# A change to a kernel

A Trainium2 kernel in raw Bass. Each change is traced through the code before it is run; then its result is given, and at the end why.

## The inputs

From the reference program:

~~~python
D_MODEL = 1024
BATCH = 1
SEQ = 512
DEPTH = 1
HEAD_DIM = 64
HEADS_PER_GROUP = 4
DILATION_GROUPS = ((128, 1), (512, 4), (2048, 16))
N_GROUPS = len(DILATION_GROUPS)
N_ATTN_HEADS = N_GROUPS * HEADS_PER_GROUP
ATTN_WIDTH = N_ATTN_HEADS * HEAD_DIM
ATTN_OUT_WIDTH = HEADS_PER_GROUP * HEAD_DIM
QUERY_BLOCK = 128
CONV_WIDTH = D_MODEL // 2
CONV_KERNEL = 31
N_BRANCHES = 2
SPLIT_POINTS = (ATTN_WIDTH, 2 * ATTN_WIDTH, 3 * ATTN_WIDTH, 3 * ATTN_WIDTH + 2 * CONV_WIDTH)
IN_COLS = 3 * ATTN_WIDTH + 2 * CONV_WIDTH + N_BRANCHES * D_MODEL
N_BUCKETS = 32
MAX_DISTANCE = 2048
N_EXPERTS = 16
N_EXPERT_GROUPS = 4
EXPERTS_PER_GROUP = N_EXPERTS // N_EXPERT_GROUPS
TOP_K = 2
D_FF_EXPERT = D_MODEL
MOE_BLOCK = 128
ALPHA = (2 * DEPTH) ** 0.25
BETA = (8 * DEPTH) ** -0.25
LN_EPS = 1e-5
kernel_name = "hybrid_dilated_attn_conformer_grouped_moe_deepnorm"
_drawn_inputs = setup_inputs
def setup_inputs(seed: int = 0) -> dict:
    key = jax.random.key(seed)
    ks = jax.random.split(key, 18)
    f32 = jnp.float32
    def nrm(k, shape, fan_in, scale=1.0):
        return jax.random.normal(k, shape, f32) * (scale * fan_in ** -0.5)
    def gain(k, shape):
        return 1.0 + 0.02 * jax.random.normal(k, shape, f32)
    def small(k, shape):
        return 0.02 * jax.random.normal(k, shape, f32)
    x = jax.random.normal(ks[0], (BATCH, SEQ, D_MODEL), f32)
    w_in = nrm(ks[1], (DEPTH, D_MODEL, IN_COLS), D_MODEL)
    w_in = w_in.at[..., 2 * ATTN_WIDTH:3 * ATTN_WIDTH].multiply(BETA)
    return {
        "x": x,
        "w_in": w_in,
        "w_attn_out": nrm(ks[2], (DEPTH, ATTN_OUT_WIDTH, D_MODEL), ATTN_OUT_WIDTH),
        "w_conv_out": nrm(ks[3], (DEPTH, CONV_WIDTH, D_MODEL), CONV_WIDTH),
        "w_o": nrm(ks[4], (DEPTH, D_MODEL, D_MODEL), D_MODEL, BETA),
        "conv_w": nrm(ks[5], (DEPTH, CONV_KERNEL, CONV_WIDTH), CONV_KERNEL),
        "conv_b": small(ks[6], (DEPTH, CONV_WIDTH)),
        "conv_ln_g": gain(ks[7], (DEPTH, CONV_WIDTH)),
        "conv_ln_b": small(ks[8], (DEPTH, CONV_WIDTH)),
        "ln_mix_g": gain(ks[9], (DEPTH, D_MODEL)),
        "ln_mix_b": small(ks[10], (DEPTH, D_MODEL)),
        "expert_w_gate_up": nrm(ks[11], (DEPTH, N_EXPERTS, D_MODEL, 2 * D_FF_EXPERT), D_MODEL, BETA),
        "expert_w_down": nrm(ks[12], (DEPTH, N_EXPERTS, D_FF_EXPERT, D_MODEL), D_FF_EXPERT, BETA),
        "ln_ffn_g": gain(ks[13], (DEPTH, D_MODEL)),
        "ln_ffn_b": small(ks[14], (DEPTH, D_MODEL)),
        "router_w": nrm(ks[15], (D_MODEL, N_EXPERTS), D_MODEL),
        "rel_bias": 0.5 * jax.random.normal(ks[16], (N_BUCKETS, N_ATTN_HEADS), f32),
    }
def setup_inputs(seed=0):
    import zlib
    import numpy as np
    out = dict(_drawn_inputs(seed))
    spreads = {}
    factors = {'conv_b': 6.404,
     'conv_ln_g': 25.363,
     'conv_ln_b': 64.631,
     'ln_ffn_g': 20.876,
     'ln_ffn_b': 21.752,
     'rel_bias': 20.761,
     'ln_mix_b': 2.702,
     'w_attn_out': 3.86}
    for name, (base, spread) in spreads.items():
        noise = np.random.default_rng([zlib.crc32(name.encode()), seed]).standard_normal(out[name].shape)
        drawn = base * np.exp(spread * noise) if base else spread * noise
        out[name] = __import__('jax').numpy.asarray(drawn.astype(out[name].dtype))
    for name, factor in factors.items():
        out[name] = (out[name] * factor).astype(out[name].dtype)
    return out
~~~

## The kernel

This version passes the check below. Parts that the changes do not touch are left out, as marked.

~~~python
from contextlib import ExitStack
import math
import numpy as np
import concourse.bass as bass
from concourse import mybir
F32 = mybir.dt.float32
F32R = mybir.dt.float32r
I32 = mybir.dt.int32
ALU = mybir.AluOpType
ACT = mybir.ActivationFunctionType
AX = mybir.AxisListType
P = 128
D = 1024
S = 512
NT = S // P
KT = D // P
HD = 64
# ... lines 18 to 20 left out
GW = HPG * HD
# ... lines 22 to 24 left out
TAPS = 31
NBUCKET = 32
MAXDIST = 2048
NE = 16
EG = 4
FF = D
ALPHA = 2.0 ** 0.25
# ... lines 32 to 34 left out
CH = 2048
CC = CH // KT
RM, HM = 3, 2
RE = 16
GU, DN = 8, 4
TAB = 32
MAXOV = TAB - 1 - NE
HALF = P // 2
# ... lines 43 to 79 stand in the diff
    for half in range(2):
        out += [("in", u0 + half * CC), ("in", u0 + CW + half * CC)]
# ... lines 82 to 90 left out
NM = len(CHUNKS)
# ... lines 92 to 116 left out
    plan, at = {}, 0
# ... lines 118 to 129 left out
def build(nc, x, w_in, w_attn_out, w_conv_out, w_o, conv_w, conv_b, conv_ln_g, conv_ln_b,
# ... lines 131 to 133 left out
    with ctx:
        base = (nc.sbuf_base + 63) // 64 * 64
        KB = 1024
        def at(name, shape, dt, kb):
            return nc.alloc_sbuf_tensor_at(name, shape, dt, offset=base + int(kb * KB)).ap()
        def sem(name):
            return ctx.enter_context(nc.semaphore(name))
# ... lines 141 to 147 left out
        x1 = at("x1", [P, NT, D], F32, 88)
# ... lines 149 to 158 left out
        xt = at("xt", [P, NT, D], F32, 144)
# ... lines 160 to 168 left out
        csil = at("csil", [P, 2, S], F32, 128)
        RAW_KB = (184.5, 160, 168.5, 176.5, 152, 40, 48, 32, 56, 72, 64, 80, 0, 8, 16, 24)
        raw_e = [at(f"raw_e{s}", [P, CH], F32, RAW_KB[s]) for s in range(RE)]
        xe = [at(f"xe{s}", [P, D], F32, (104, 108)[s]) for s in range(2)]
# ... lines 173 to 188 stand in the diff
        small = [194.5]
        def tiny(name, shape, dt=F32):
            n = int(np.prod(shape[1:])) * 4
            t = at(name, shape, dt, small[0])
            small[0] += (n + 31) // 32 * 32 / KB
            return t
        ident = tiny("ident", [P, P])
# ... lines 196 to 226 left out
        gb = tiny("gb", [P, 2, KT])
# ... lines 228 to 235 left out
        rows = tiny("rows", [P, NT, 2, 2], I32)
        etf = tiny("etf", [P, TAB + 1])
        eti = tiny("eti", [P, TAB + 1], I32)
        idf = tiny("idf", [P, 2])
        idz = tiny("idz", [P, 2])
        gidx = tiny("gidx", [P, 1], I32)
        sidx = tiny("sidx", [P, 1], I32)
        empty = tiny("empty", [P, 2 * TAB], I32)
        slots = tiny("slots", [P, 2 * TAB], I32)
        rwg = tiny("rwg", [P, KT, NE])
        lsT = at("lsT", [HPG, NG, S], F32, 112)
        lsR = at("lsR", [STACK, NG, S], F32R, 104)
        pairs_r = at("pairs_r", [STACK, 2, P], F32R, 110)
        mxT = at("mxT", [HPG, S], F32, 118)
        assert base + small[0] * KB <= nc.sbuf_usable_end, small
# ... lines 251 to 257 stand in the diff
        raw_in_m = [sem(f"raw_in_m{s}") for s in range(RM)]
        SHARED = {5: 1, 6: 2, 7: 0}
        raw_in = [raw_in_m[SHARED[s]] if s in SHARED else sem(f"raw_in{s}") for s in range(RE)]
        M_USES = [len(range(SHARED[s], NM, RM)) if s in SHARED else 0 for s in range(RE)]
        front_in, front_hi, front_lo = sem("front_in"), sem("front_hi"), sem("front_lo")
        hi_ready, lo_ready = sem("hi_ready"), sem("lo_ready")
        chunk_used = sem("chunk_used")
# ... lines 265 to 277 left out
        att_t, pt_evac, att_o, o_evac = sem("att_t"), sem("pt_evac"), sem("att_o"), sem("o_evac")
        ln_den, lse_ready, lse_T, mixv, mix_exp, mix_F, mixc, aT_sum, aT_hi, aT_ready = (
            sem(n) for n in ("ln_den", "lse_ready", "lse_T", "mixv", "mix_exp", "mix_F", "mixc", "aT_sum", "aT_hi",
                             "aT_ready"))
        cT_done, cstat, cnorm, cb_T, c_silu, c_hi, c_ready = (
# ... lines 283 to 290 stand in the diff
        ln1_scaled, ln1_gain = sem("ln1_scaled"), sem("ln1_gain")
        rwv, rw_sum, nmr_ready = sem("rwv"), sem("rw_sum"), sem("nmr_ready")
        row_T, row_sb, x1n_out = (sem(n) for n in ("row_T", "row_sb", "x1n_out"))
        fin_w, fin_0, fin_last = sem("fin_w"), sem("fin_0"), sem("fin_last")
        pool_set, lnf_in = sem("pool_set"), sem("lnf_in")
        idv, sel_blk, idx_mm = (sem(n) for n in ("idv", "sel_blk", "idx_mm"))
        xe_in = [sem(f"xe_in{s}") for s in range(2)]
        xe_late, second, xe_T, xt_ready = (sem(n) for n in ("xe_late", "second", "xe_T", "xt_ready"))
        silu_done, he_ready, he_T, hT_ready = (sem(n) for n in ("silu_done", "he_ready", "he_T", "hT_ready"))
        yc_ready, ye_ready, y_late, ye_free = (sem(n) for n in ("yc_ready", "ye_ready", "y_late", "ye_free"))
# ... lines 301 to 304 left out
        fin_s, fin_a, fv, fin_ready, lgv, crstd, lrstd, frstd, csd, lsd, fsd = (
            sem(n) for n in ("fin_s", "fin_a", "fv", "fin_ready", "lgv", "crstd", "lrstd", "frstd", "csd", "lsd", "fsd"))
        out_st = sem("out_st")
        win_v = w_in.rearrange("a (k p) c -> p (a k) c", p=P)
        wco_v = w_conv_out.rearrange("a (k p) c -> p (a k) c", p=P)
# ... lines 310 to 319 stand in the diff
            kind, c = CHUNKS[n]
# ... lines 321 to 329 left out
        def in_tiles(tile, n):
# ... lines 331 to 338 stand in the diff
            def fetch(slot, src):
                dst = raw_e[slot]
# ... lines 341 to 352 stand in the diff
            sp.dma_start(ident, c_square[0]).then_inc(sq_in, 16)
            for t in range(NT):
                sp.dma_start(xt[:, t], x_v[:, t]).then_inc(token_in[t], 16)
            for n in range(NM):
# ... lines 357 to 368 left out
                dst, src = in_tiles(raw_m[n % RM], n), mixer_source(n)
                if n == 0:
                    sp.dma_start(dst[:, 0:FRONT], src[:, 0:FRONT]).then_inc(front_in, 16)
                    dst, src = dst[:, FRONT:], src[:, FRONT:]
# ... lines 373 to 379 left out
            sp.wait_ge(wo_used, 3)
            for slot in (8, 9):
                fetch(slot, early[slot])
            sp.wait_ge(wo_done, NT)
# ... lines 384 to 412 stand in the diff
            sp.wait_ge(y_out[0], FIXED // 2 * 16)
            sp.wait_ge(y_out[1], FIXED // 2 * 16)
            sp.wait_ge(y_late, (nblk - FIXED + 1) * 16)
            sp.wait_ge(second, 32)
# ... lines 417 to 426 left out
        def _(pool):
# ... lines 428 to 467 left out
            def fetch_rows(dst, index, table, done):
                pool.indirect_dma_start(dst, None, table, bass.IndirectOffsetOnAxis(index, 0),
                                        bounds_check=S - 1, oob_is_err=False).then_inc(done, 16)
            def store_rows(index, src, done):
                pool.indirect_dma_start(yd, bass.IndirectOffsetOnAxis(index, 0), src, None,
                                        bounds_check=2 * S - 1, oob_is_err=False).then_inc(done, 16)
            def gather(i):
# ... lines 475 to 483 stand in the diff
                store_rows(slots[0:n, 2 * i + 1:2 * i + 2], ye[i % 2][0:n], y_out[i % 2])
                if i == WIDE:
                    store_rows(slots[0:HALF, 2 * SECOND + 1:2 * SECOND + 2], ye2, second)
# ... lines 487 to 489 left out
            fetch_rows(xe[1], gidx, x1n, xe_in[1])
            pool.wait_ge(slots_clear, 16)
            pool.wait_ge(dest_ready, 1)
            for t in range(NT):
# ... lines 494 to 506 stand in the diff
                scatter(i - 1)
            scatter(FIXED - 2)
            pool.wait_ge(tables, 1)
            nblk = pool.value_load(eti[0:1, TAB:TAB + 1], min_val=0, max_val=MAXOV) + NE
# ... lines 511 to 521 left out
            with pool.Fori(FIXED, nblk) as i:
                pool.wait_ge(xe_T, i)
                pool.sem_inc(steps_begun, 1)
# ... lines 525 to 531 stand in the diff
            pool.wait_ge(residual, 1)
# ... lines 533 to 541 left out
        def _(pe):
# ... lines 543 to 814 left out
            for t in range(NT - 1):
                rest = NT - 1 - t
                mm = pe.matmul(ps[:, 1, (t + 1) * NE:NT * NE].rearrange("p (t e) -> p t e", e=NE), ones,
                               sel[:, t].unsqueeze(1).to_broadcast([P, rest, NE]), start=False, stop=(rest == 1),
                               skip_group_check=True)
# ... lines 820 to 823 left out
            n0 = slots_of(0)
            def pick_rows(pair):
# ... lines 826 to 830 left out
                for k in (2 * pair, 2 * pair + 1):
                    for t in range(NT):
                        mm = pe.matmul(ps[:, 6 + pair % 2, k % 2 * P:k % 2 * P + n0], x1[:, t, k * P:(k + 1) * P],
                                       pe_sel[:, 0, t, 0:n0], start=(t == 0), stop=(t == NT - 1))
                mm.then_inc(row_T, 1)
            def lookup():
                pe.wait_ge(sel_blk, 2)
# ... lines 838 to 909 stand in the diff
                pick_rows(0)
                pick_rows(1)
                lookup()
                for c in range(GU):
                    if c == 1:
                        pick_rows(2)
# ... lines 916 to 973 stand in the diff
                act.wait_ge(raw_in_m[n % RM], 16 * (n // RM + 1))
# ... lines 975 to 1125 left out
            act.activation(warm, cst[:, 36:37], ACT.Exp)
            act.wait_ge(rv, NT + 2)
# ... lines 1128 to 1204 stand in the diff
                    act.wait_ge(token_in[t + 1], 32)
                    act.activation(yt[t + 1][:, 0], yt[t + 1][:, 0], ACT.Copy, scale=gwt[:, 0, t + 1:t + 2]
# ... lines 1207 to 1213 left out
        def _(dve):
# ... lines 1215 to 1467 left out
            def gate_weights():
                link(dve.tensor_tensor(c4[:, 6], c4[:, 4], c4[:, 5], ALU.add))
                link(dve.reciprocal(c4[:, 6], c4[:, 6]))
                link(dve.tensor_tensor(gwt, c4[:, 4:6], c4[:, 6:7].to_broadcast([P, 2, NT]), ALU.mult))
# ... lines 1472 to 1520 left out
            def block_table():
                at_ = iota[:, 0:TAB].unsqueeze(2).to_broadcast([P, TAB, NE])
# ... lines 1523 to 1532 left out
            def select(i):
                for t in range(NT):
                    ins = dve.tensor_scalar(pe_sel[:, i, t], iota, rank[:, t, i:i + 1], sel[:, t, i:i + 1],
                                            ALU.is_equal, ALU.mult)
                ins.then_inc(sel_blk, 1)
            def indices():
# ... lines 1539 to 1544 left out
                dve.wait_ge(idv, 3)
# ... lines 1546 to 1590 stand in the diff
            indices()
# ... lines 1592 to 1624 stand in the diff
                dve.wait_ge(token_in[t], 32)
                if t == 0:
                    dve.scalar_tensor_tensor(o, yt[t][:, 0], gwt[:, 0, t:t + 1], x1[:, t], ALU.mult, ALU.add
# ... lines 1628 to 1650 left out
    for place, at in enumerate(BY_PLACE):
# ... lines 1652 to 1682 left out
def kernel(**inputs):
# ... lines 1684 to 1689 left out
    for name, a in [(n, inputs[n]) for n in _INS] + [("c_square", sq), ("c_bucket", tb), ("ln_mix_columns", columns)]:
        a = np.ascontiguousarray(a)
        arrays[f"in_{name}"] = a
        args.append(nc.dram_tensor(f"in_{name}", a.shape, mybir.dt.from_np(a.dtype), kind="ExternalInput").ap())
    args.append(nc.dram_tensor("out_0", (1, S, D), F32, kind="ExternalOutput").ap())
# ... lines 1695 to 1697 left out
~~~

## The check

Each version is built for the chip and then run in the instruction-level simulator with its race detector on. The run must end, and the outputs must be finite and agree with the reference within bounds. A version can fail by a data race, a semaphore race, a deadlock, NaN or inf, wrong values, a read of memory that it has not written, or a refusal by the build. The simulator fills memory that was never written with NaN and refuses most reads of bytes that still belong to an earlier tile. The race detector takes semaphore waits and drains, with what follows from them, as order. Queue order serves between TensorE's matmuls and transposes, except in the row-tile case below; on another engine it does not order a compute instruction's write after an earlier compute instruction's read, whatever the distance. It also counts as data races, when nothing orders them, two engines on one PSUM bank and 32-partition quadrant, reads included; two matmuls from different row tiles of one tiling mode into one bank and quadrant; and two Pool instructions in which different Q7 cores both read or both write the same 16 partitions, the cores being counted from each operand's start partition. A wait on an engine's compute instruction covers its earlier compute instructions. Most reads of SBUF or PSUM bytes last written under another tensor's name are refused, padding included.

## Change 1, to the kernel above

~~~diff
--- before.py
+++ after.py
@@ -43,37 +43,41 @@
 STRIP = 32
 STACK = 32 + HPG
 FRONT = KT // 2
-WIDE = 10
-FULL = 6
-PARTS = ((0, 3), (0, 3), (0, 2), (0, 3), (0, 2), (0, 1), (1, 0), (0, 3),
-         (0, 3), (0, 1), (1, 2), (0, 1), (0, 3), (0, 3), (0, 2), (0, 2))
-BY_PLACE = (0, 1, WIDE, FULL, 3, 7, 8, 12, 13, 2, 4, 14, 15, 5, 9, 11)
+SHARE = (2, 3, 1, 1, 1, 4, 2, 6, 1, 3, 3, 3, 3, 3, 2, 2)
+WIDE = 7
+BY_PLACE = (0, 1, WIDE, 5, 9, 10, 11, 12, 13, 6, 14, 15, 2, 3, 4, 8)
 FIXED = NE - 1
 SECOND = TAB - 1
 SKIP = 8 * S
-def block_parts(i):
-    return PARTS[i] if isinstance(i, int) else PARTS[FIXED]
+STEPS = [(i, half) for i in range(FIXED) for half in ((None,) if SHARE[i] <= 3 else (0, 1))]
+EXTRA = len(STEPS) - FIXED
+def strips_of(i):
+    return SHARE[i] if isinstance(i, int) else SHARE[FIXED]
 def slots_of(i):
-    full, strips = block_parts(i)
-    return P * full + STRIP * strips
+    return STRIP * strips_of(i)
+def banks_of(j):
+    if not isinstance(j, int):
+        return SHARE[FIXED]
+    i, half = STEPS[j]
+    return SHARE[i] if half is None else SHARE[i] // 2
+def gate_bank(j):
+    return 0 if isinstance(j, int) and j == 0 else 3
+def gates(half):
+    return GU if half is None else GU // 2
+def downs(half):
+    return DN if half is None else DN // 2
 def chunk_places():
-    gate, down, at = {}, {}, 0
-    for i in range(FIXED):
-        gate[i], at = at, at + GU
-        if i > 0 and i - 1 not in down:
-            down[i - 1], at = at, at + DN
-        if i == WIDE - 1:
-            down[i], at = at, at + DN
+    gate, down, at = [], [], 0
+    for j, (i, half) in enumerate(STEPS):
+        gate.append(at)
+        at += gates(half)
+        if j > 0:
+            down.append(at)
+            at += downs(STEPS[j - 1][1])
     return gate, down, at
 GATE_AT, DOWN_AT, STATIC = chunk_places()
-def gate_place(i):
-    return GATE_AT[i] if isinstance(i, int) and i < FIXED else i * 12 + (STATIC - 12 * FIXED)
-def down_place(i):
-    return DOWN_AT[i] if isinstance(i, int) and i in DOWN_AT else i * 12 + (STATIC - 12 * FIXED + 12 + GU)
-def down_bank(i):
-    if not isinstance(i, int):
-        return 3
-    return 2 if i == WIDE else 4 if FULL - 2 <= i <= FULL else 3
+SPLIT = {GATE_AT[j] + c for j, (_, half) in enumerate(STEPS) if half is not None for c in range(gates(half))}
+LATE = STATIC - 12 * FIXED
 def mixer_chunks():
     q0, k0, v0, u0, g0 = 0, AW, 2 * AW, 3 * AW, 3 * AW + 2 * CW
     out = []
@@ -173,16 +177,13 @@
         xe2 = at("xe2", [HALF, D], F32, 112)
         ye2 = at("ye2", [HALF, D], F32, 112)
         ye = [at(f"ye{s}", [P, D], F32, (116, 120)[s]) for s in range(2)]
-        xt_full = at("xt_full", [P, KT, P], F32, 124)
         pe_sel = at("pe_sel", [P, 2, NT, P], F32, 128)
-        he_full = at("he_full", [P, FF], F32, 128)
         wide = at("wide", [P, TAB, NE], F32, 132)
         wide2 = at("wide2", [P, TAB, NE], F32, 134)
         x1T = [at("x1T0", [P, D], F32, 128), at("x1T1", [P, D], F32, 132)]
-        hT_full = at("hT_full", [P, KT, P], F32, 132)
         strip = at("strip", [P, 3, 512], F32, 136)
         hT = at("hT", [P, 3, 4, 2, STRIP], F32, 142)
-        xt_strip = [at(f"xt_strip{s}", [P, KT, 3 * STRIP], F32, (145, 148)[s]) for s in range(2)]
+        xt_strip = [at(f"xt_strip{s}", [P, KT * (3, 6)[s] * STRIP], F32, (145, 124)[s]) for s in range(2)]
         yt = [at(f"yt{t}", [P, 2, D], F32, (0, 8, 16, 24)[t]) for t in range(NT)]
         ot = [at(f"ot{t}", [P, D], F32, 32 + 4 * t) for t in range(NT)]
         lnf = at("lnf", [P, 2, D], F32, RAW_KB[6])
@@ -251,7 +252,6 @@
         ps = ctx.enter_context(nc.psum_tensor("ps", [P, 8, S], F32)).ap()
         grow = nc.dram_tensor("grow", [HPG, NG, GTW], F32).ap()
         gtab = nc.dram_tensor("gtab", [NG * HPG, P, GTW], F32).ap()
-        x1d = nc.dram_tensor("x1d", [S, D], F32).ap()
         x1n = nc.dram_tensor("x1n", [S, D], F32).ap()
         yd = nc.dram_tensor("yd", [2 * S, D], F32).ap()
         slotd = nc.dram_tensor("slotd", [P * TAB, 2], I32).ap()
@@ -283,8 +283,8 @@
             sem(n) for n in ("cT_done", "cstat", "cnorm", "cb_T", "c_silu", "c_hi", "c_ready"))
         sig1, sig0 = sem("sig1"), sem("sig0")
         mcv, mga, merged_sum, m_hi, m_ready = (sem(n) for n in ("mcv", "mga", "merged_sum", "m_hi", "m_ready"))
-        xr_in, wo_done, wo_used, lnv, x1_ready, x1_out = (
-            sem(n) for n in ("xr_in", "wo_done", "wo_used", "lnv", "x1_ready", "x1_out"))
+        xr_in, wo_done, wo_used, lnv, x1_ready = (
+            sem(n) for n in ("xr_in", "wo_done", "wo_used", "lnv", "x1_ready"))
         x1_T, x1T_sb, logits, rv, r_exp, sel_ready, rank_mm, tables = (
             sem(n) for n in ("x1_T", "x1T_sb", "logits", "rv", "r_exp", "sel_ready", "rank_mm", "tables"))
         newton, residual = sem("newton"), sem("residual")
@@ -310,10 +310,10 @@
         wao_v = w_attn_out.rearrange("a (k p) c -> p (a k) c", p=P)
         wo_v = w_o.rearrange("a (k p) c -> p (a k) c", p=P)
         wgu_v = expert_w_gate_up.rearrange("a e (k p) c -> (a e) k p c", p=P)
+        wgh_v = expert_w_gate_up.rearrange("a e (j k p) (t h c) -> (a e) h j p k t c", p=P, k=2, t=2, h=2)
         wdn_v = expert_w_down.rearrange("a e (c k p) n -> (a e) c p k n", p=P, k=2)
         x_v = x.rearrange("b (t p) d -> p (b t) d", p=P)
         out_v = out.rearrange("b (t p) d -> (b t) p d", p=P)
-        x1d_v = x1d.rearrange("(t p) d -> t p d", p=P)
         x1n_v = x1n.rearrange("(t p) d -> t p d", p=P)
         yd_v = yd.rearrange("(t p k) d -> t p k d", p=P, k=2)
         def mixer_source(n):
@@ -331,8 +331,15 @@
             kind, _ = CHUNKS[n]
             k = {"in": KT, "vpair": 4, "conv": CT, "attn": 2, "o": 2}[kind]
             return tile.rearrange("p (k c) -> p k c", k=k)
+        def rows_of(i):
+            n = slots_of(i)
+            flat = xt_strip[i % 2] if isinstance(i, int) else xt_strip[1]
+            return flat[:, 0:KT * n].rearrange("p (k c) -> p k c", c=n)
+        def wide_rows(i, g, o):
+            tile = ye[i % 2] if g < 4 else ye2
+            return tile[g % 4 * STRIP:(g % 4 + 1) * STRIP, o * 256:(o + 1) * 256]
         def landed(p):
-            return 16 * (M_USES[p % RE] + p // RE + 1)
+            return 16 * (M_USES[p % RE] + p // RE + 1 + sum(q in SPLIT for q in range(p % RE, p + 1, RE)))
         block = ctx.enter_context(nc.Block())
         @block.sync
         def _(sp):
@@ -341,12 +348,25 @@
                 if len(src.shape) == 3:
                     dst = dst.rearrange("p (k c) -> p k c", k=2)
                 sp.dma_start(dst, src).then_inc(raw_in[slot], 16)
-            def expert(v, e):
-                return v[e] if isinstance(e, int) else v[bass.ds(e, 1)].rearrange(
-                    "a c p n -> (a c) p n" if len(v.shape) == 4 else "a c p k n -> (a c) p k n")
+            def fetch_half(slot, src):
+                dst = raw_e[slot].rearrange("p (k t c) -> p k t c", k=2, t=2)
+                for k in range(2):
+                    sp.dma_start(dst[:, k], src[:, k]).then_inc(raw_in[slot], 16)
+            def gate_source(e, half, c):
+                if isinstance(e, int):
+                    return wgu_v[e, c] if half is None else wgh_v[e, half, c]
+                if half is None:
+                    return wgu_v[bass.ds(e, 1)].rearrange("a c p n -> (a c) p n")[c]
+                return wgh_v[bass.ds(e, 1)].rearrange("a h j p k t c -> (a h) j p k t c")[half][c]
+            def down_source(e, c):
+                return wdn_v[e, c] if isinstance(e, int) else wdn_v[bass.ds(e, 1)].rearrange(
+                    "a c p k n -> (a c) p k n")[c]
             def load(p, src):
                 sp.wait_ge(chunk_used, p - RE + 1)
-                fetch(p % RE, src)
+                if p in SPLIT:
+                    fetch_half(p % RE, src)
+                else:
+                    fetch(p % RE, src)
             def load_late(p, slot, src):
                 sp.wait_ge(chunk_used, p - 11)
                 fetch(slot, src)
@@ -384,29 +404,29 @@
             for slot in range(10, RE):
                 fetch(slot, early[slot])
             for c in range(DN):
-                load(down_place(0) + c, wdn_v[0, c])
+                load(DOWN_AT[0] + c, down_source(0, c))
             sp.wait_ge(tables, 1)
             ids = [0, 1]
-            for i in range(2, FIXED):
-                ids.append(sp.value_load(eti[0:1, i:i + 1], min_val=0, max_val=NE - 1))
-                for c in range(GU):
-                    load(gate_place(i) + c, expert(wgu_v, ids[i])[c])
-                for j in range(max(i - 1, 1), i + 1 if i == WIDE - 1 else i):
-                    if j == WIDE - 1 and i == WIDE:
-                        continue
-                    for c in range(DN):
-                        load(down_place(j) + c, expert(wdn_v, ids[j])[c])
+            for j in range(2, len(STEPS)):
+                i, half = STEPS[j]
+                if i == len(ids):
+                    ids.append(sp.value_load(eti[0:1, i:i + 1], min_val=0, max_val=NE - 1))
+                for c in range(gates(half)):
+                    load(GATE_AT[j] + c, gate_source(ids[i], half, c))
+                before, part = STEPS[j - 1]
+                for c in range(downs(part)):
+                    load(DOWN_AT[j - 1] + c, down_source(ids[before], DN // 2 * (part or 0) + c))
             nblk = sp.value_load(eti[0:1, TAB:TAB + 1], min_val=0, max_val=MAXOV) + NE
             with sp.Fori(FIXED, nblk) as i:
                 cur = sp.value_load(eti[0:1, bass.ds(i, 1)], min_val=0, max_val=NE - 1)
                 prev = sp.value_load(eti[0:1, bass.ds(i - 1, 1)], min_val=0, max_val=NE - 1)
                 for c in range(GU):
-                    load_late(gate_place(i) + c, c, expert(wgu_v, cur)[c])
+                    load_late(i * 12 + LATE + c, c, gate_source(cur, None, c))
                 for c in range(DN):
-                    load_late(gate_place(i) + GU + c, GU + c, expert(wdn_v, prev)[c])
+                    load_late(i * 12 + LATE + GU + c, GU + c, down_source(prev, c))
             final = sp.value_load(eti[0:1, bass.ds(nblk - 1, 1)], min_val=0, max_val=NE - 1)
             for c in range(DN):
-                load_late(nblk * 12 - 4 + c, c, expert(wdn_v, final)[c])
+                load_late(nblk * 12 - 4 + c, c, down_source(final, c))
             sp.wait_ge(chunk_used, nblk * 12 - 9)
             for j, v in enumerate((ln_ffn_g, ln_ffn_b)):
                 sp.dma_start(lnf[:, j], bass.AP(v.tensor, 0, [[0, P], [1, D]])).then_inc(lnf_in, 16)
@@ -475,9 +495,9 @@
                 n = min(slots_of(i), P)
                 if i >= 3:
                     pool.wait_ge(xe_T, i - 2)
-                fetch_rows(xe[i % 2][0:n], slots[0:n, 2 * i:2 * i + 1], x1d, xe_in[i % 2])
+                fetch_rows(xe[i % 2][0:n], slots[0:n, 2 * i:2 * i + 1], x1n, xe_in[i % 2])
                 if i == WIDE:
-                    fetch_rows(xe2, slots[0:HALF, 2 * SECOND:2 * SECOND + 1], x1d, second)
+                    fetch_rows(xe2, slots[0:HALF, 2 * SECOND:2 * SECOND + 1], x1n, second)
             def scatter(i):
                 n = min(slots_of(i), P)
                 pool.wait_ge(ye_ready, i + 1)
@@ -494,13 +514,9 @@
                 for k in range(2):
                     pool.indirect_dma_start(slotd, bass.IndirectOffsetOnAxis(dsti[:, k, t:t + 1], 0), rows[:, t, k], None,
                                             bounds_check=P * TAB - 1, oob_is_err=False).then_inc(slots_out, 16)
-            for t in range(NT):
-                pool.wait_ge(x1_ready, t + 1)
-                pool.dma_start(x1d_v[t], x1[:, t]).then_inc(x1_out, 16)
             pool.wait_ge(slots_out, 16 * 2 * NT)
             pool.dma_start(slots, slotd.rearrange("(s i) c -> s (i c)", s=P)).then_inc(slots_in, 16)
             pool.wait_ge(slots_in, 16)
-            pool.wait_ge(x1_out, 16 * NT)
             gather(2)
             for i in range(1, FIXED - 1):
                 gather(i + 2)
@@ -525,7 +541,7 @@
                 pool.tensor_copy(gidx[0:HALF], slots[0:HALF, bass.ds(2 * i + 2, 1)]).then_inc(pidx, 1)
                 pool.wait_ge(pidx, (i - FIXED) * 2 + 1)
                 pool.sem_inc(steps_begun, 1)
-                fetch_rows(xe[1][0:HALF], gidx[0:HALF], x1d, xe_late)
+                fetch_rows(xe[1][0:HALF], gidx[0:HALF], x1n, xe_late)
                 pool.sem_inc(steps_begun, 1)
                 store_last(i - 1, (i - FIXED) * 2 + 2)
             store_last(nblk - 1, (nblk - FIXED) * 2 + 1)
@@ -838,72 +854,71 @@
                 for t in range(NT):
                     mm = pe.matmul(ps[:, 4, 0:2], pe_sel[:, 1, t], vt[:, t], start=(t == 0), stop=(t == NT - 1))
                 mm.then_inc(idx_mm, 1)
-            def transpose_rows(i):
-                full, strips = block_parts(i)
-                n = STRIP * strips
-                if not (isinstance(i, int) and i == 1):
-                    pe.wait_ge(hT_ready, i - 1)
+            def transpose_rows(i, done):
+                n = min(slots_of(i), P)
+                if not (isinstance(done, int) and done == 0):
+                    pe.wait_ge(hT_ready, done)
                 if isinstance(i, int):
                     pe.wait_ge(xe_in[i % 2], (i + 1) // 2 * 16)
                 else:
                     pe.wait_ge(xe_late, (i - FIXED) * 16)
                     pe.sem_inc(steps_begun, 1)
                 src = xe[i % 2] if isinstance(i, int) else xe[1]
-                if full:
+                for k in range(KT):
+                    mm = pe.transpose(ps[:, 6 + k // 4, k % 4 * n:(k % 4 + 1) * n], src[0:n, k * P:(k + 1) * P],
+                                      ident[0:n, 0:n])
+                if isinstance(i, int) and i == WIDE:
+                    pe.wait_ge(second, 16)
                     for k in range(KT):
-                        mm = pe.transpose(ps[:, 6 + k // 4, k % 4 * P:(k % 4 + 1) * P], src[:, k * P:(k + 1) * P], ident)
-                if strips:
-                    if full:
-                        pe.wait_ge(second, 16)
-                        src = xe2
-                    for k in range(KT):
-                        dst = ps[:, 2, k * n:(k + 1) * n] if full else ps[:, 6 + k // 4, k % 4 * n:(k % 4 + 1) * n]
-                        mm = pe.transpose(dst, src[0:n, k * P:(k + 1) * P], ident[0:n, 0:n])
+                        mm = pe.transpose(ps[:, 5, k * HALF:(k + 1) * HALF], xe2[:, k * P:(k + 1) * P],
+                                          ident[0:HALF, 0:HALF])
                 mm.then_inc(xe_T, 1)
-            def gate_chunk(i, c, w, xt):
-                full, strips = block_parts(i)
-                if full:
-                    for s in range(4):
-                        mm = pe.matmul(ps[:, s], xt_full[:, c], w[:, s * 512:(s + 1) * 512],
-                                       start=(c == 0), stop=(c == GU - 1))
-                for g in range(strips):
+            def gate_chunk(i, c, w, xt, bank):
+                for g in range(strips_of(i)):
                     for s in range(4):
                         at_ = slice(s * STRIP, (s + 1) * STRIP)
-                        mm = pe.matmul(ps[at_, 4 * full + g], xt[:, c, g * STRIP:(g + 1) * STRIP],
+                        mm = pe.matmul(ps[at_, bank + g], xt[:, c, g * STRIP:(g + 1) * STRIP],
                                        w[:, s * 512:(s + 1) * 512], start=(c == 0), stop=(c == GU - 1))
                 mm.then_inc(chunk_used, 1)
+            def half_gate_chunk(i, c, w, xt, bank):
+                for k in (2 * c, 2 * c + 1):
+                    for g in range(strips_of(i)):
+                        for s in range(4):
+                            at_ = slice(s * STRIP, (s + 1) * STRIP)
+                            col = k % 2 * D + s * 256
+                            mm = pe.matmul(ps[at_, bank + g // 2, g % 2 * 256:(g % 2 + 1) * 256],
+                                           xt[:, k, g * STRIP:(g + 1) * STRIP], w[:, col:col + 256],
+                                           start=(k == 0 and g % 2 == 0), stop=(k == KT - 1), skip_group_check=True)
+                mm.then_inc(chunk_used, 1)
             def down_chunk(i, c, w):
-                full, strips = block_parts(i)
-                bank = down_bank(i)
-                if full:
-                    for k in range(2):
-                        for o in range(2):
-                            mm = pe.matmul(ps[:, bank + o], hT_full[:, 2 * c + k],
-                                           w[:, k * D + o * 512:k * D + (o + 1) * 512],
-                                           start=(c + k == 0), stop=(c == DN - 1 and k == 1))
-                for g in range(strips):
+                for g in range(strips_of(i)):
                     for k in range(2):
                         for o in range(2):
                             at_ = slice((2 * k + o) * STRIP, (2 * k + o + 1) * STRIP)
                             kk = 2 * c + k
-                            mm = pe.matmul(ps[at_, bank + 2 * full + g], hT[:, g, kk % 4, kk // 4],
+                            mm = pe.matmul(ps[at_, g], hT[:, g, kk % 4, kk // 4],
                                            w[:, k * D + o * 512:k * D + (o + 1) * 512],
                                            start=(c == 0), stop=(c == DN - 1))
                 mm.then_inc(chunk_used, 1)
-            def transpose_hidden(i):
-                full, strips = block_parts(i)
-                pe.wait_ge(he_ready, i + 1)
-                pe.wait_ge(xt_ready, i + 1)
-                if not isinstance(i, int):
+            def half_down_chunk(i, half, c, w):
+                for k in (2 * c, 2 * c + 1):
+                    for g in range(strips_of(i)):
+                        for s in range(4):
+                            at_ = slice(s * STRIP, (s + 1) * STRIP)
+                            col = k % 2 * D + s * 256
+                            mm = pe.matmul(ps[at_, g // 2, g % 2 * 256:(g % 2 + 1) * 256],
+                                           hT[:, g // 2, g % 2 * 2 + k % 2, k // 2], w[:, col:col + 256],
+                                           start=(half == 0 and k == 0 and g % 2 == 0), stop=(half == 1 and k == 3),
+                                           skip_group_check=True)
+                mm.then_inc(chunk_used, 1)
+            def transpose_hidden(j, rows):
+                pe.wait_ge(he_ready, j + 1)
+                pe.wait_ge(xt_ready, rows)
+                if not isinstance(j, int):
                     pe.sem_inc(steps_begun, 1)
-                if full:
-                    for k in range(KT):
-                        mm = pe.transpose(ps[:, 6 + k // 4, k % 4 * P:(k % 4 + 1) * P],
-                                          he_full[:, k * P:(k + 1) * P], ident)
-                for g in range(strips):
+                for g in range(banks_of(j)):
                     for b in range(4):
-                        bank = 5 if full else 6 + g // 2
-                        mm = pe.transpose(ps[:, bank, (g % 2 * 4 + b) * HALF:(g % 2 * 4 + b + 1) * HALF],
+                        mm = pe.transpose(ps[:, 6 + g // 2, (g % 2 * 4 + b) * HALF:(g % 2 * 4 + b + 1) * HALF],
                                           strip[HALF:P, g, b * P:(b + 1) * P], ident[HALF:P, HALF:P])
                 mm.then_inc(he_T, 1)
             def first_block():
@@ -916,58 +931,64 @@
                         pick_rows(3)
                     pe.wait_ge(row_sb, c // 2 + 1)
                     pe.wait_ge(raw_in[c], landed(c))
-                    gate_chunk(0, c, raw_e[c], xt_strip[0])
+                    gate_chunk(0, c, raw_e[c], rows_of(0), gate_bank(0))
                     if c == GU - 3:
                         pe.wait_ge(row_sb, KT // 2)
-                        transpose_rows(1)
-            def gate_up(i):
+                        transpose_rows(1, 0)
+            def gate_up(j):
+                i, half = STEPS[j]
                 pe.wait_ge(xt_ready, i)
-                pe.wait_ge(he_ready, i)
-                if i == WIDE or i == WIDE + 2:
-                    pe.wait_ge(ye_ready, i if i == WIDE else i - 1)
-                for c in range(GU):
-                    p = gate_place(i) + c
+                if j > 1:
+                    pe.wait_ge(he_ready, j)
+                for c in range(gates(half)):
+                    p = GATE_AT[j] + c
                     pe.wait_ge(raw_in[p % RE], landed(p))
-                    gate_chunk(i, c, raw_e[p % RE], xt_strip[i % 2])
-                transpose_rows(i + 1)
-            def down(i):
-                pe.wait_ge(hT_ready, i + 1)
-                if i > 0:
+                    if half is None:
+                        gate_chunk(i, c, raw_e[p % RE], rows_of(i), gate_bank(j))
+                    else:
+                        half_gate_chunk(i, c, raw_e[p % RE], rows_of(i), gate_bank(j))
+                if half != 0:
+                    transpose_rows(i + 1, j)
+            def down(j):
+                i, half = STEPS[j]
+                pe.wait_ge(hT_ready, j + 1)
+                if i > 0 and half != 1:
                     pe.wait_ge(ye_ready, i)
-                for c in range(DN):
-                    p = down_place(i) + c
+                for c in range(downs(half)):
+                    p = DOWN_AT[j] + c
                     pe.wait_ge(raw_in[p % RE], landed(p))
-                    down_chunk(i, c, raw_e[p % RE])
-            USES = STATIC // RE
+                    if half is None:
+                        down_chunk(i, c, raw_e[p % RE])
+                    else:
+                        half_down_chunk(i, half, c, raw_e[p % RE])
+            USES = [M_USES[s] + STATIC // RE + sum(q in SPLIT for q in range(s, STATIC, RE)) for s in range(RE)]
             def late_gate_up(i):
                 pe.wait_ge(xt_ready, i)
-                pe.wait_ge(he_ready, i)
+                pe.wait_ge(he_ready, i + EXTRA)
                 for c in range(GU):
-                    pe.wait_ge(raw_in[c], (i - FIXED + USES + M_USES[c] + 1) * 16)
-                    gate_chunk(i, c, raw_e[c], xt_strip[1])
-                transpose_rows(i + 1)
+                    pe.wait_ge(raw_in[c], (i - FIXED + USES[c] + 1) * 16)
+                    gate_chunk(i, c, raw_e[c], rows_of(i), gate_bank(i))
+                transpose_rows(i + 1, i + EXTRA)
             def late_down(i, first, nth):
-                pe.wait_ge(hT_ready, i + 1)
+                pe.wait_ge(hT_ready, i + EXTRA + 1)
                 pe.wait_ge(ye_ready, i)
                 for c in range(DN):
-                    pe.wait_ge(raw_in[first + c], (nth + M_USES[first + c]) * 16)
+                    pe.wait_ge(raw_in[first + c], (nth + USES[first + c]) * 16)
                     down_chunk(i, c, raw_e[first + c])
             first_block()
-            transpose_hidden(0)
-            for i in range(1, FIXED):
-                gate_up(i)
-                if i != WIDE:
-                    down(i - 1)
-                transpose_hidden(i)
-                if i == WIDE - 1:
-                    down(i)
+            transpose_hidden(0, 1)
+            for j in range(1, len(STEPS)):
+                i, half = STEPS[j]
+                gate_up(j)
+                down(j - 1)
+                transpose_hidden(j, i if half == 0 else i + 1)
             pe.wait_ge(tables, 1)
             nblk = pe.value_load(eti[0:1, TAB:TAB + 1], min_val=0, max_val=MAXOV) + NE
             with pe.Fori(FIXED, nblk) as i:
                 late_gate_up(i)
-                late_down(i - 1, GU, i - FIXED + USES + 1)
-                transpose_hidden(i)
-            late_down(nblk - 1, 0, nblk - FIXED + USES + 1)
+                late_down(i - 1, GU, i - FIXED + 1)
+                transpose_hidden(i + EXTRA, i + 1)
+            late_down(nblk - 1, 0, nblk - FIXED + 1)
         @block.scalar
         def _(act):
             def cut(n):
@@ -1128,77 +1149,65 @@
             act.activation(pr, pr, ACT.Exp).then_inc(r_exp, 1)
             standardise(NT - 2)
             standardise(NT - 1)
-            def two_banks(bank, parts=slice(0, P)):
-                return ps[parts, bank:bank + 2].rearrange("p a c -> p (a c)")
-            def silu(i):
-                full, strips = block_parts(i)
-                act.wait_ge(chunk_used, gate_place(i) + GU)
-                if not (isinstance(i, int) and i == 0):
-                    act.wait_ge(he_T, i)
-                if full:
-                    ins = act.activation(he_full, two_banks(0), ACT.Silu)
-                if strips:
-                    ins = act.activation(strip[HALF:P, 0:strips], ps[0:HALF, 4 * full:4 * full + strips], ACT.Silu)
-                ins.then_inc(silu_done, 1)
+            def silu(j, used):
+                act.wait_ge(chunk_used, used)
+                if not (isinstance(j, int) and j == 0):
+                    act.wait_ge(he_T, j)
+                n, bank = banks_of(j), gate_bank(j)
+                act.activation(strip[HALF:P, 0:n], ps[0:HALF, bank:bank + n], ACT.Silu).then_inc(silu_done, 1)
             def rows(i):
-                full, strips = block_parts(i)
-                n = STRIP * strips
                 act.wait_ge(xe_T, i)
-                if full:
-                    ins = act.activation(xt_full, two_banks(6).rearrange("p (k c) -> p k c", c=P), ACT.Copy)
-                if strips:
-                    dst = (xt_strip[i % 2] if isinstance(i, int) else xt_strip[1])[:, :, 0:n]
-                    src = ps[:, 2, 0:KT * n] if full else ps[:, 6:8, 0:4 * n]
-                    if full:
-                        ins = act.activation(dst, src.rearrange("p (k c) -> p k c", c=n), ACT.Copy)
-                    else:
-                        ins = act.activation(dst.rearrange("p (a k) c -> p a k c", a=2),
-                                             src.rearrange("p a (k c) -> p a k c", c=n), ACT.Copy)
+                n = min(slots_of(i), P)
+                dst = rows_of(i)
+                for k in range(KT):
+                    ins = act.activation(dst[:, k, 0:n], ps[:, 6 + k // 4, k % 4 * n:(k % 4 + 1) * n], ACT.Identity,
+                                         scale=gb[:, 0, k:k + 1], bias=gb[:, 1, k:k + 1])
+                if isinstance(i, int) and i == WIDE:
+                    for k in range(KT):
+                        ins = act.activation(dst[:, k, P:P + HALF], ps[:, 5, k * HALF:(k + 1) * HALF], ACT.Identity,
+                                             scale=gb[:, 0, k:k + 1], bias=gb[:, 1, k:k + 1])
                 ins.then_inc(xt_ready, 1)
             def output(i, used):
-                full, strips = block_parts(i)
-                bank = down_bank(i)
+                n = strips_of(i)
                 act.wait_ge(chunk_used, used)
                 if not (isinstance(i, int) and i == 0):
                     act.wait_ge(ye_ready, i)
-                if full:
+                if n <= 3:
+                    ins = act.activation(strip[0:HALF, 0:n], ps[HALF:P, 0:n], ACT.Copy)
+                else:
                     act.wait_ge(y_out[i % 2], i // 2 * 16)
-                    ins = act.activation(ye[i % 2][:, 0:512], ps[:, bank], ACT.Copy)
-                if strips:
-                    first = bank + 2 * full
-                    ins = act.activation(strip[0:HALF, 0:strips], ps[HALF:P, first:first + strips], ACT.Copy)
+                    for g in range(n):
+                        for o in range(2):
+                            ins = act.activation(wide_rows(i, g, o),
+                                                 ps[o * STRIP:(o + 1) * STRIP, g // 2, g % 2 * 256:(g % 2 + 1) * 256],
+                                                 ACT.Copy)
                 ins.then_inc(yc_ready, 1)
-            n0, n1 = slots_of(0), slots_of(1)
+            n0 = slots_of(0)
             def picked(pair):
                 act.wait_ge(row_T, pair + 1)
                 for k in (2 * pair, 2 * pair + 1):
-                    ins = act.activation(xt_strip[0][:, k], ps[:, 6 + pair % 2, k % 2 * P:k % 2 * P + n0], ACT.Identity,
+                    ins = act.activation(rows_of(0)[:, k], ps[:, 6 + pair % 2, k % 2 * P:k % 2 * P + n0], ACT.Identity,
                                          scale=gb[:, 0, k:k + 1], bias=gb[:, 1, k:k + 1])
                 ins.then_inc(row_sb, 1)
-            def fetched():
-                act.wait_ge(xe_T, 1)
-                for k in range(KT):
-                    ins = act.activation(xt_strip[1][:, k], ps[:, 6 + k // 4, k % 4 * n1:(k % 4 + 1) * n1], ACT.Identity,
-                                         scale=gb[:, 0, k:k + 1], bias=gb[:, 1, k:k + 1])
-                ins.then_inc(xt_ready, 1)
             for pair in range(KT // 2):
                 picked(pair)
             act.activation(warm, cst[:, 36:37], ACT.Silu)
-            fetched()
-            silu(0)
-            for i in range(1, FIXED):
-                silu(i)
-                rows(i + 1)
-                if i != WIDE:
-                    output(i - 1, down_place(i - 1) + DN)
-                if i == WIDE - 1:
-                    output(i, down_place(i) + DN)
+            rows(1)
+            silu(0, GU)
+            for j in range(1, len(STEPS)):
+                i, half = STEPS[j]
+                silu(j, GATE_AT[j] + gates(half))
+                if half != 0:
+                    rows(i + 1)
+                before, part = STEPS[j - 1]
+                if part != 0:
+                    output(before, DOWN_AT[j - 1] + downs(part))
             act.wait_ge(tables, 1)
             nblk = act.value_load(eti[0:1, TAB:TAB + 1], min_val=0, max_val=MAXOV) + NE
             with act.Fori(FIXED, nblk) as i:
-                silu(i)
+                silu(i + EXTRA, i * 12 + LATE + GU)
                 rows(i + 1)
-                output(i - 1, gate_place(i) + GU + DN)
+                output(i - 1, i * 12 + LATE + GU + DN)
             output(nblk - 1, nblk * 12)
             for t in range(NT):
                 if t + 1 < NT:
@@ -1546,45 +1555,42 @@
                 dve.tensor_copy(gidx, idf[:, 0:1]).then_inc(idv, 1)
             def two_banks(bank, parts=slice(0, P)):
                 return ps[parts, bank:bank + 2].rearrange("p a c -> p (a c)")
-            def multiply(i):
-                full, strips = block_parts(i)
-                dve.wait_ge(silu_done, i + 1)
-                if full:
-                    ins = dve.tensor_tensor(he_full, he_full, two_banks(2), ALU.mult)
-                if strips:
-                    gate = strip[HALF:P, 0:strips]
-                    ins = dve.tensor_tensor(gate, gate, ps[HALF:P, 4 * full:4 * full + strips], ALU.mult)
-                ins.then_inc(he_ready, 1)
-            def hidden(i):
-                full, strips = block_parts(i)
-                dve.wait_ge(he_T, i + 1)
-                if full:
-                    ins = dve.tensor_copy(hT_full.rearrange("p k c -> p (k c)"), two_banks(6))
-                if strips:
-                    src = ps[:, 5, 0:strips * 256] if full else two_banks(6)[:, 0:strips * 256]
-                    ins = dve.tensor_copy(hT[:, 0:strips].rearrange("p g b h c -> p (g b h c)"), src)
-                ins.then_inc(hT_ready, 1)
+            def multiply(j):
+                n, bank = banks_of(j), gate_bank(j)
+                dve.wait_ge(silu_done, j + 1)
+                gate = strip[HALF:P, 0:n]
+                dve.tensor_tensor(gate, gate, ps[HALF:P, bank:bank + n], ALU.mult).then_inc(he_ready, 1)
+            def hidden(j):
+                n = banks_of(j)
+                dve.wait_ge(he_T, j + 1)
+                dve.tensor_copy(hT[:, 0:n].rearrange("p g b h c -> p (g b h c)"), two_banks(6)[:, 0:n * 256]
+                                ).then_inc(hT_ready, 1)
             def output(i):
-                full, strips = block_parts(i)
-                first = down_bank(i) + 2 * full
-                dst = ye2 if full else ye[0] if not isinstance(i, int) else ye[i % 2]
+                n = strips_of(i)
+                dst = ye[i % 2] if isinstance(i, int) else ye[0]
                 dve.wait_ge(yc_ready, i + 1)
                 if not isinstance(i, int):
                     dve.wait_ge(ye_free, i - FIXED + 2)
                 elif i >= 2:
                     dve.wait_ge(y_out[i % 2], i // 2 * 16)
-                if full:
-                    ins = dve.tensor_copy(ye[i % 2][:, 512:D], ps[:, first - 1])
-                for g in range(strips):
-                    for o in range(2):
-                        at_ = slice(o * STRIP, (o + 1) * STRIP)
-                        ins = dve.tensor_tensor(dst[g * STRIP:(g + 1) * STRIP, o * 512:(o + 1) * 512],
-                                                ps[at_, first + g], strip[at_, g], ALU.add)
+                if n <= 3:
+                    for g in range(n):
+                        for o in range(2):
+                            at_ = slice(o * STRIP, (o + 1) * STRIP)
+                            ins = dve.tensor_tensor(dst[g * STRIP:(g + 1) * STRIP, o * 512:(o + 1) * 512],
+                                                    ps[at_, g], strip[at_, g], ALU.add)
+                else:
+                    for g in range(n):
+                        for o in range(2, 4):
+                            ins = dve.tensor_copy(wide_rows(i, g, o),
+                                                  ps[o * STRIP:(o + 1) * STRIP, g // 2, g % 2 * 256:(g % 2 + 1) * 256])
                 ins.then_inc(ye_ready, 1)
             def gain_shift(t):
                 dve.tensor_tensor(x1[:, t], x1[:, t], lnm[:, 0], ALU.mult).then_inc(ln1_gain, 1)
                 dve.wait_ge(ln1_gain, t + 1)
                 dve.tensor_tensor(x1[:, t], x1[:, t], lnm[:, 1], ALU.add).then_inc(x1_ready, 1)
+                dve.wait_ge(x1_ready, t + 1)
+                dve.tensor_scalar(x1[:, t], x1[:, t], ALPHA, None, ALU.mult).then_inc(residual, 1)
             select(0)
             select(1)
             counts()
@@ -1592,33 +1598,28 @@
             order_experts()
             block_table()
             slot_addresses()
+            gate_weights()
+            multiply(0)
+            hidden(0)
             dve.wait_ge(ln_in, 32)
             dve.wait_ge(row_T, KT // 2)
             dve.wait_ge(x1n_out, 16 * NT)
-            gain_shift(0)
-            gain_shift(1)
-            multiply(0)
-            gain_shift(2)
-            gain_shift(3)
-            gate_weights()
-            hidden(0)
-            for i in range(1, FIXED):
-                multiply(i)
-                if i != WIDE:
-                    output(i - 1)
-                hidden(i)
-                if i == WIDE - 1:
-                    output(i)
+            for t in range(NT):
+                gain_shift(t)
+            for j in range(1, len(STEPS)):
+                multiply(j)
+                before, part = STEPS[j - 1]
+                if part != 0:
+                    output(before)
+                hidden(j)
             dve.wait_ge(tables, 1)
             nblk = dve.value_load(eti[0:1, TAB:TAB + 1], min_val=0, max_val=MAXOV) + NE
             with dve.Fori(FIXED, nblk) as i:
-                multiply(i)
+                multiply(i + EXTRA)
                 output(i - 1)
-                hidden(i)
+                hidden(i + EXTRA)
             output(nblk - 1)
-            dve.wait_ge(x1_out, 16 * NT)
-            dve.tensor_scalar(x1, x1, ALPHA, None, ALU.mult).then_inc(residual, 1)
-            dve.wait_ge(residual, 1)
+            dve.wait_ge(residual, NT)
             dve.wait_ge(lnf_in, 32)
             for t in range(NT):
                 o = ot[t]
~~~

### Trace

1. Hunks in order.
 - Shapes: `SHARE`, `WIDE=7`, `BY_PLACE`, `STEPS`, `GATE_AT`, `DOWN_AT`, `SPLIT` replace `PARTS`.
 - SBUF: `xt_full`, `he_full` and `hT_full` go. `xt_strip[1]` moves to 124 KB.
 - DRAM and semaphores: `x1d` and `x1_out` go.
 - SP: the half view `wgh_v`, `fetch_half`, and new `landed` counts.
 - Pool: gathers read `x1n`, and the x1 stores and their waits go.
 - PE: gates go to banks 3-5 (block 0 to bank 0 on), downs to 0-2, wide rows to bank 5; half chunks are added.
 - ACT: `rows` applies `gb`, and `output` has a wide form.
 - DVE: `multiply`, `hidden` and `output` are recast, and `gain_shift` also scales by `ALPHA` and raises `residual`.

2. Schedule. Blocks 5 (4 strips) and 7 (6 strips) split, so `len(STEPS)=17` and `EXTRA=2`. Gates take 13*8+4*4=120 chunks. Downs of steps 0..15 take 12*4+4*2=56. `STATIC=176`, `LATE=-4`. First trips: gate 0 at 0-7, gate 1 at 8-15, down 0 at 16-19. Middle: step 5 gates 56-59, step 6 gates 64-67, down 5 at 68-69, step 7 gates 70-77, down 6 at 78-79, step 8 gates 80-83, step 9 gates 88-91. Last: step 16 gates 164-171, down 15 at 172-175. PE issues `gate_up(j)` and then `down(j - 1)`, the same order, so `chunk_used` counts match.

3. Does a split load upset the slot counts? Split chunks use slots 8-11, 0-3, 0-3, 8-11, each adding one extra 16. `landed(64)` for slot 0 is 16*(M_USES+5+1), the full total after both halves of that load. SP refills only after `chunk_used >= p - RE + 1`, so no later increment can fill the wait. `USES[0]` is M_USES+11+2, and the first late wait adds one. The final down asks slot 0 for nblk-15+1 late uses; the loop made nblk-15 and the final load adds one. `load_late` at p=184 waits 173, and slot 8 was last used by chunk 168. Closed.

4. Half layout. `wgh_v` gives columns t*1024+h*512+c. In SBUF each k holds 512 gate then 512 up columns. `half_gate_chunk` takes `col = k % 2 * D + s * 256`, so quadrants 0 and 1 hold gate and 2 and 3 hold up, which is the pairing `silu` and `multiply` use. After the transpose, `hT[p, g', b, s]` is hidden half*512+s*256+(b%2)*128+p of token group 2g'+b//2. `half_down_chunk` reads `hT[:, g // 2, g % 2 * 2 + k % 2, k // 2]`, hidden half*512+k*128, and the source chunk `DN // 2 * part + c` holds the same 128 rows in its part `k % 2`. Values agree.

5. Do two groups in one bank destroy each other? `start` is set only for `g % 2 == 0` at the first k. The Trainium skill's PSUM page says a `first_mm` clears the bits of the bank over the quadrants written, and a later matmul without it overwrites where the bit is clear. Group g=1 comes after g=0 in the same k and quadrant, so it overwrites and then accumulates. Between down(5) and down(6) PE touches banks 3-7 only, so the partial sums in 0 and 1 survive. Closed.

6. Bank ownership. `gate_up(1)` omits the `he_ready` wait, but `transpose_hidden(0, 1)` ahead of it on PE has already waited `he_ready >= 1`; block 0's gates are in banks 0-1 and it writes 3-5, disjoint. `down(0)` writes 0-1 after `hT_ready >= 1`, which follows `multiply(0)` and its `silu_done` wait. From j=2, `he_ready >= j` covers reads of 3-5. Bank 5 for `xe2` is written in step 7, whose gates have two strips (banks 3, 4); step 8 waits `xt_ready >= 7` before using bank 5. Bank 4 holds `lookup`'s result; `gate_up(1)` needs `xt_ready`, hence `xe_in[1]`, hence `gidx` by DVE. Another reader of 3-5, in `counts`, lies in lines left out.

7. Banks 6-7. Step 5 has no row transpose: `transpose_hidden(5, 5)` follows `down(4)`, which waited `hT_ready >= 5`. Then `transpose_rows(6, 6)` waits `hT_ready >= 6`. In the loop `transpose_rows(i + 1, i + EXTRA)` at i=15 waits 17, all static `hidden` calls. `late_down(14)` waits 17 too. Closed.

8. SBUF. `xt_strip[1]` is 8*192*4=6144 bytes, 124-130 KB. `rows(1)` fills 3 KB; `rows(7)` reaches 130, over `pe_sel` at 128, whose PE reads precede the `xe_T` that ACT waits for. Even blocks need at most 96 columns, and `xt_strip[0]` holds 96. A tensor at 124-128 still live at `rows(1)` would lie in lines left out; no printed line puts one there.

9. Wide output. For i=5 ACT writes o=0,1 and DVE o=2,3 of `ye[1]`. ACT waits `y_out[1] >= 32`, scatters 1 and 3. For i=7 it waits 48, scatters 1, 3, 5; scatter(5) follows gather(8), which needs only `xe_T >= 6`. `ye2` overlays `xe2` after ACT's `rows(7)` saw `xe_T`; DVE follows through `yc_ready`. All 64 rows of `ye2` are written before the scatter. PE's next down waits `ye_ready`.

10. `x1n` instead of `x1d`. `rows` applies gain and shift from `gb`, as `fetched` did. Block 1 already gathers from `x1n` earlier on Pool, so its readiness wait sits ahead, in lines left out. `gain_shift` overwrites x1 after `row_T >= 4` and `x1n_out`, with waits `ln1_gain` and `x1_ready` between the three writes. `residual` now reaches 4; DVE waits NT. Pool waits only 1: is a later tile exposed? Pool's last store needs the DVE output of block nblk-1, issued after every `gain_shift`, and a wait on an engine's compute instruction covers its earlier compute instructions. The exact wait in `store_last` is unprinted.

11. Deadlock around the start. DVE runs `multiply(0)`, `hidden(0)` before its x1 waits. These need PE `transpose_hidden(0, 1)`, which needs `rows(1)`, from `xe_in[1]`, from `gidx`, produced earlier by `indices()`. No cycle. For j, ACT does silu, rows, output and DVE multiply, output, hidden, in step with PE's gate, down, transpose.

12. Build. `wgh_v[bass.ds(e, 1)]` merges `(a h)` where a has size 1 and h has stride 512, unlike the older merges whose strides were contiguous. A unit dimension adds no address, so the merge is well defined, though the builder's handling is not printed. Names removed appear in no printed line.

13. Weighing. No step reaches a fault. The riskiest new access is `rows(1)` writing 124-127 KB so early, closed only by no printed tensor living there, with the unit merge second. The half accumulation is closed by the `start` condition. The forecast is that this version passes.

Verdict before the run: it passes the check (chance of passing: 77 in 100).

### Result

The version passed the check. It also gave the right result on a Trainium2 chip.

## Why change 1 passed

A near version produced NaN or inf:

~~~text
NonfiniteError: yd has 11264 nan elements, 4.296875%
~~~

From that version to this one:

~~~diff
--- before.py
+++ after.py
@@ -44,7 +44,7 @@
 STACK = 32 + HPG
 FRONT = KT // 2
-SHARE = (2, 3, 1, 1, 1, 4, 2, 6, 1, 3, 3, 3, 2, 3, 3, 2)
+SHARE = (2, 3, 1, 1, 1, 4, 2, 6, 1, 3, 3, 3, 3, 3, 2, 2)
 WIDE = 7
-BY_PLACE = (0, 1, WIDE, 5, 9, 10, 11, 13, 14, 6, 12, 15, 2, 3, 4, 8)
+BY_PLACE = (0, 1, WIDE, 5, 9, 10, 11, 12, 13, 6, 14, 15, 2, 3, 4, 8)
 FIXED = NE - 1
 SECOND = TAB - 1
~~~

The change could break most easily where static block 14 meets the late code. Its gate runs in `gate_up(16)` with `SHARE[14]` strips. Its down runs as `late_down(i - 1, ...)` and its output as `output(i - 1)` inside `Fori(FIXED, nblk)`, where `i` is not an int and `strips_of` returns `SHARE[FIXED]`, that is `SHARE[15]`. So `SHARE[14]` must not exceed `SHARE[15]`. The passing line `SHARE = (2, 3, 1, 1, 1, 4, 2, 6, 1, 3, 3, 3, 3, 3, 2, 2)` gives 2 and 2: 64 slots on both sides.

The near version has 3 in entry 14 and 2 in entry 15, with `BY_PLACE` permuted so that each place keeps the same number of strips. Block 14 then owns 96 slots, but PE's `late_down` and the late `output` of ACT and DVE handle only two strips, slots 0 to 63. Results for slots 64 to 95 are never formed. Its store is `store_last(14, ...)`, whose width is left out.

The message fits: 11264 is 11 rows of 1024, and 4.296875% is 11 of 256 rows, the size of one token tile of `yd_v`. Likely those are token choices whose slots lay in that third strip, read from `yd` while still unwritten. The rule comes from the code; the NaN fill comes from the check.

The trace in hindsight. The forecast was right. Steps 2 to 7 carry it: the schedule, slot counts, half layouts, the `start` condition and bank ownership, and their recounted numbers hold (`STATIC` 176, slot 8's wait of 173 against its last chunk 168, `hT_ready` 17). Missing is the width of block 14 across the handover: step 7 names `late_down(14)` for its semaphore and never compares `SHARE[14]` with `SHARE[15]`. Steps 6, 8, 10 and 12 rested partly on left-out lines: a bank reader in `counts`, tensors at 124 KB, the wait in `store_last`, and the builder's merge of `(a h)`. The pass settles the merge, and, for this run, the early write of `rows(1)` and those orders.

To carry over. When per-block sizes are retuned in a kernel whose last static block is finished by code with a runtime index, check that this block's size fits the one size the runtime code uses.
